# A change to a kernel

A Trainium2 kernel in Tile. Each change is traced through the code before it is run; then its result is given, and at the end why.

## The inputs

From the reference program:

~~~python
D_MODEL = 1024
BATCH = 1
SEQ = 1024
DEPTH = 2
HEAD_DIM = 64
N_MIXERS = 2
A_Q_HEADS = 16
A_KV_HEADS = 4
A_HALF_WINDOW = 128
B_GROUPS = ((128, 1), (512, 4), (2048, 16))
B_Q_HEADS = 8
B_KV_HEADS = 2
D_FF = -(-8 * D_MODEL // (3 * 256)) * 256
A_QKV = (A_Q_HEADS + 2 * A_KV_HEADS) * HEAD_DIM
B_QKV = len(B_GROUPS) * (B_Q_HEADS + 2 * B_KV_HEADS) * HEAD_DIM
A_OUT = A_Q_HEADS * HEAD_DIM
B_OUT = B_Q_HEADS * HEAD_DIM
N_A_LAYERS = (DEPTH + 1) // 2
N_B_LAYERS = DEPTH // 2
RMS_EPS = 1e-6
NEG = -1e30
kernel_name = "hybrid_window_dilated_alibi_encoder"
_drawn_inputs = setup_inputs
def setup_inputs(seed: int = 0) -> dict:
    key = jax.random.key(seed)
    ks = jax.random.split(key, 16)
    D = D_MODEL
    nrm = lambda k, shape, scale: jax.random.normal(k, shape, jnp.float32) * scale
    return {
        "x": nrm(ks[0], (BATCH, SEQ, D), 1.0),
        "c": nrm(ks[1], (BATCH, D), 1.0),
        "ada_w": nrm(ks[2], (DEPTH, D, 6 * D), 0.5 * D ** -0.5),
        "ada_b": nrm(ks[3], (DEPTH, 6 * D), 0.1),
        "norm_mix": 1.0 + nrm(ks[4], (DEPTH, D), 0.05),
        "norm_ffn": 1.0 + nrm(ks[5], (DEPTH, D), 0.05),
        "ffn_w_in": nrm(ks[6], (DEPTH, D, 2 * D_FF), D ** -0.5),
        "ffn_w_out": nrm(ks[7], (DEPTH, D_FF, D), D_FF ** -0.5),
        "a_w_in": nrm(ks[8], (N_A_LAYERS, D, A_QKV), D ** -0.5),
        "a_w_out": nrm(ks[9], (N_A_LAYERS, A_OUT, D), A_OUT ** -0.5),
        "a_sink": nrm(ks[10], (N_A_LAYERS, A_Q_HEADS), 0.5),
        "b_w_in": nrm(ks[11], (N_B_LAYERS, D, B_QKV), D ** -0.5),
        "b_w_out": nrm(ks[12], (N_B_LAYERS, B_OUT, D), B_OUT ** -0.5),
        "final_norm": 1.0 + nrm(ks[13], (D,), 0.05),
    }
def setup_inputs(seed=0):
    import zlib
    import numpy as np
    out = dict(_drawn_inputs(seed))
    spreads = {}
    factors = {'norm_mix': 5.23, 'a_sink': 64.0}
    for name, (base, spread) in spreads.items():
        noise = np.random.default_rng([zlib.crc32(name.encode()), seed]).standard_normal(out[name].shape)
        drawn = base * np.exp(spread * noise) if base else spread * noise
        out[name] = jnp.asarray(drawn.astype(out[name].dtype))
    for name, factor in factors.items():
        out[name] = (out[name] * factor).astype(out[name].dtype)
    return out
~~~

## The kernel

This version passes the check below. Parts that the changes do not touch are left out, as marked.

~~~python
from collections import deque
from contextlib import ExitStack
import concourse.bass as bass
import concourse.tile as tile
from concourse import mybir
F = mybir.dt.float32
R = mybir.dt.float32r
I32 = mybir.dt.int32
AF = mybir.ActivationFunctionType
ALU = mybir.AluOpType
AX = mybir.AxisListType
P = 128
D = 1024
KT = D // P
T = 1024
HT = 512
NF = 22
# ... lines 18 to 25 left out
V_NM, V_NF, V_FN, V_C, V_AB = 0, 16, 32, 40, 48
V_W = 144
N_FIRST = 6
# ... lines 29 to 31 left out
PRE_BUFS = 4, 1
PRE = (2,) * 14
PRE_LAG = 4
N_DVE = 5
A_BUFS = 2
RAW1 = 3
FILL_A = ((0, 1), (2, 1), (3, 6), (4.5, 6), (19, 62), (31, 120), (31.5, 121), (32, 136))
FILL_B = ((0, 38), (4, 47), (8, 56), (17, 76), (19, 81), (20, 98), (20.5, 98), (22, 100), (33, 143), (38, 158), (41.5, 192), (60, 214))
# ... lines 40 to 49 stand in the diff
WAITS = (0, 2, 2, 1)
FIRST_D = tuple((d, 1) for d in range(8))
N_MAX = max(n for _, n in FIRST_D)
def f32(ap):
    return ap.bitcast(F)
def halves(t):
    return slice(t * HT, (t + 1) * HT)
def head_rows(par):
    return slice(64 * par, 64 * par + 64), slice(64 - 64 * par, 128 - 64 * par)
def run(steps):
    for _ in steps:
        pass
class Trunk:
# ... lines 63 to 69 stand in the diff
        return self.tc.tile_pool(name=name, bufs=1, reuse_waits="tile")
    def psum(self, name):
        return self.tc.tile_pool(name=name, bufs=1, space=bass.MemoryType.PSUM, reuse_waits="tile")
    def setup(self):
        nc, ctx, a = self.nc, self.ctx, self.a
        self.const = ctx.enter_context(self.sb("const"))
        self.main = ctx.enter_context(self.sb("main"))
        self.psn = ctx.enter_context(self.psum("psn"))
        self.banks = deque([(self.psn, "d", 2)])
        self.wslots = deque([(self.main, 2)])
        self.norm_bank = self.bank
# ... lines 81 to 83 left out
        self.vec = c.tile([P, V_W], F, name="vec")
        self.ones = c.tile([P, P], F, name="ones")
        self.cond = c.tile([P, KT], F, name="cond")
        self.mod = c.tile([P, 2, 48], F, name="mod")
# ... lines 88 to 90 left out
        nc.sync.dma_start(self.vec, a["vec"])
        nc.vector.memset(self.ones, 1.0)
        nc.scalar.activation(self.cond, self.vec[:, V_C:V_C + KT], AF.Silu)
    def setup_late(self):
# ... lines 95 to 97 left out
        nc.gpsimd.tensor_scalar(self.sink[:, 1], self.sink[:, 0], -1.0, None, op0=ALU.mult)
    def ada_columns(self, layer, acc, tr, pool, cols):
        nc = self.nc
        n = acc.shape[1] // P
        nc.vector.transpose(tr, acc)
        red = pool.tile([P, 4 * n], F, name="ada_r", tag="ada_r", bufs=2)
        nc.vector.tensor_reduce(red, tr.rearrange("p (b j) -> p b j", j=32), axis=AX.X, op=ALU.add)
        yield
        ps = self.norm_bank()
        rv = red.rearrange("p (j b) -> p b j", b=4)
        for b in range(4):
            nc.tensor.matmul(ps[32 * b:32 * b + 32, 0:n], lhsT=self.cst[:, C_SEL:C_SEL + 32], rhs=rv[:, b], start=True, stop=True)
        bias = self.vec[:, V_AB + 48 * layer:V_AB + 48 * layer + 48]
        nc.vector.tensor_tensor(self.mod[:, layer, cols], ps[:, 0:n], bias[:, cols], op=ALU.add)
    def ada_gain(self, layer, j, k0, k1):
# ... lines 113 to 126 stand in the diff
                else:
                    nc.vector.scalar_tensor_tensor(acc, w, s, acc, op0=ALU.mult, op1=ALU.add)
# ... lines 129 to 153 stand in the diff
    def load_w(self, src, w):
        pool, n = self.raw[0]
        self.raw.rotate(1)
        raw = pool.tile([P, D], F, name="raw", tag="raw", bufs=n)
        self.nc.sync.dma_start(raw, src)
        self.split_w(w, raw)
        return w
    def fetch(self):
        key = self.plan.popleft()
        src = self.a[key[0]][key[1:]]
        pool, n = self.wslots[0]
        self.wslots.rotate(-1)
        self.ready.append((key, self.load_w(src, pool.tile([P, 2, D], R, name="w", tag="w", bufs=n))))
    def weight(self, *key):
        while len(self.ready) < len(self.wslots) and self.plan:
            self.fetch()
        got, w = self.ready.popleft()
# ... lines 171 to 177 stand in the diff
            nc.scalar.activation(ssq, x, AF.Square)
        else:
            tag, n = self.sq
            sq = pool.tile([P, HT], F, name="sq", tag=tag, bufs=n)
            nc.scalar.activation(sq, x, AF.Square)
            self.summed = nc.vector.tensor_tensor(ssq, ssq, sq, op=ALU.add).ins
    def rms(self, ssq, eng=None):
        nc = self.nc
        ps = self.norm_bank()
        for j in range(4):
            mm = nc.tensor.matmul(ps[:, j:j + 1], lhsT=ssq[:, j * P:(j + 1) * P], rhs=self.ones[:, 0:1], start=True, stop=True)
        self.norm_mm = [mm.ins]
        st = self.main.tile([P, 3, 4], F, name="st", tag="nst", bufs=2)
        v, y, t = st[:, 0], st[:, 1], st[:, 2]
        nc.scalar.activation(v, ps[:, 0:4], AF.Copy, bias=EPS, scale=1.0 / D)
        e = eng or nc.gpsimd
        e.tensor_scalar(y.bitcast(I32), v.bitcast(I32), -0.5, float(0x5F3759DF), op0=ALU.mult, op1=ALU.add)
        for _ in range(3):
            e.tensor_tensor(t, y, y, op=ALU.mult)
            if eng is nc.vector:
                e.scalar_tensor_tensor(t, t, -0.5, v, op0=ALU.mult, op1=ALU.mult)
                self.newton = e.scalar_tensor_tensor(y, t, 1.5, y, op0=ALU.add, op1=ALU.mult).ins
            else:
                e.tensor_tensor(t, t, v, op=ALU.mult)
                e.tensor_scalar(t, t, -0.5, 1.5, op0=ALU.mult, op1=ALU.add)
                e.tensor_tensor(y, y, t, op=ALU.mult)
        rb = self.norm_bank()
# ... lines 205 to 208 left out
    def htile(self, shape, dtype=R):
        return self.main.tile([P] + shape, dtype, name="h", tag="h", bufs=8)
    def modulate(self, x, k, rb, layer, j, pool, h, low="v"):
# ... lines 212 to 223 left out
        for _ in range(KT // 2):
# ... lines 225 to 227 left out
    def norm_half(self, xs, ssq, layer, j, pool, eng=None, lows="v" * KT):
# ... lines 229 to 233 left out
    def acc3(self, ps, w, x, first, last):
        mm = self.nc.tensor.matmul
        mm(ps, lhsT=w[0], rhs=x[0], start=first, stop=False)
        mm(ps, lhsT=w[0], rhs=x[1], start=False, stop=False)
        mm(ps, lhsT=w[1], rhs=x[0], start=False, stop=last)
    def project_steps(self, ps, w, h, n=KT):
# ... lines 240 to 244 left out
    def project(self, ps, w, h):
        run(self.project_steps(ps, w, h))
# ... lines 247 to 252 left out
    def weave(self, unit, first, second):
        got = None
        gens = deque(g for g in (second, first) if g is not None)
        n = 0
        while gens:
            g = gens.popleft()
            try:
                next(g)
                gens.append(g)
            except StopIteration as e:
                if g is first:
                    got = e.value
# ... lines 265 to 267 left out
        return got
# ... lines 269 to 277 left out
    def fill_step(self):
        self.made += 1
        with ExitStack() as es:
            if len(self.marks) > self.look:
                es.enter_context(self.tc.issue_after(self.marks[-1 - self.look]))
# ... lines 283 to 285 left out
                self.fill.popleft()
    def project_rows(self, ps, w, h, c):
        ws = [(v[:, 0, k], v[:, 1, k]) for v in w for k in range(v.shape[2])]
        for k in range(KT):
# ... lines 290 to 312 stand in the diff
        return pool.tile([P, HT], F, name="ps_d", tag=tag, bufs=n)
# ... lines 314 to 333 stand in the diff
            pss[gu, t] = self.bank()
        pair = [self.project_steps(pss[gu, t], ws[gu], h) for gu in range(2)]
        for _ in range(KT):
            for p in pair:
                next(p, None)
            yield
# ... lines 340 to 397 stand in the diff
        tiles = [att.tile([P, per, width], F, name="p", tag="p", bufs=np) for _ in range(4 // per)]
        pt = [p[:, g] for p in tiles for g in range(per)]
        for p in tiles if zero else ():
            nc.gpsimd.memset(p[:, :, zero], 0.0)
        for g in range(4):
# ... lines 403 to 405 left out
            self.marks.append(mm.ins)
            nc.vector.tensor_tensor_reduce(pt[g][:, lo:hi], ps[:, lo:hi], bias[g][:, lo:hi], -1.0,
                                           -NEG if sink is None else sink[1][:, g:g + 1],
                                           op0=ALU.add, op1=ALU.min, accum_out=n[:, g:g + 1])
            yield
        if sink is not None:
            st = att.tile([P, 2, 4], F, name="st", tag="st", bufs=6)
            e, r = st[:, 0], st[:, 1]
            nc.vector.tensor_tensor(e, sink[0], n, op=ALU.add)
# ... lines 415 to 419 left out
        nc.vector.tensor_tensor(l, l, e, op=ALU.add)
        nc.vector.reciprocal(r, l)
        for g in range(4):
            if g < 3:
                nc.vector.tensor_scalar(pt[g][:, lo:hi], pt[g][:, lo:hi], r[:, g:g + 1], None, op0=ALU.mult)
# ... lines 425 to 427 left out
    def weigh(self, psp, att, pt, chunks, out, low, par):
# ... lines 429 to 431 left out
        todo = []
# ... lines 433 to 448 left out
        for _ in range(WAITS[len(chunks)]):
# ... lines 450 to 457 left out
    def stack_q(self, ps, par, out, view=lambda ap: ap):
# ... lines 459 to 462 left out
    def bias_tiles(self, pool, dist, slopes, bufs, eng=None):
        bs = []
        for s in slopes:
            b = pool.tile([P, 384], F, name="bias", tag="bias", bufs=bufs)
            (eng or self.nc.gpsimd).tensor_scalar(b[:, 0:dist.shape[1]], dist, -s, None, op0=ALU.mult)
            bs.append(b)
        return bs
    def out_spill(self, t, d, ps, layer, x_src, x_dst, ssq, pool):
        nc = self.nc
        x = pool.tile([P, HT], F, name="xst", tag="t2", bufs=self.t2)
        nc.sync.dma_start(x, x_src[d, :, halves(t)])
        self.residual(x, ps, layer, 2, d)
        nc.sync.dma_start(x_dst[d], x)
        self.square(x, d, ssq, pool)
        got = self.att.tile([P, HT], F, name="xm", tag="q", bufs=16)
        nc.sync.dma_start(got, x_dst[d])
        return got
    def start(self):
# ... lines 481 to 483 left out
        self.kh = [att.tile([P, T], R, name=f"kh{i}") for i in range(4)]
        self.kl = [att.tile([P, T], R, name=f"kl{i}") for i in range(4)]
        self.vt = att.tile([P, 8, 4, P], R, name="vt")
        self.q = {}
        self.plan.extend(("a_w_q", 1, g) for g in range(4) if 6 + g >= N_FIRST)
        self.plan.extend(("a_w_k", j) for j in range(2))
        self.plan.extend(("a_w_q", p, g) for p in range(2) for g in range(4))
# ... lines 491 to 498 stand in the diff
        self.raw2 = self.raw2_es.enter_context(self.sb("raw2"))
        with self.sb("start") as st, self.sb("first") as sf, self.psum("ps_start") as psp:
            xs = [[], []]
            ssq1 = st.tile([P, HT], F, name="ssq1")
            def load_x(t, i):
                xs[t].append(self.htile([4, HT], F) if (t, i) == (1, 0) else st.tile([P, 4, HT], F, name="xs", tag="xs", bufs=2))
                for k in range(0, 4, 2):
                    nc.sync.dma_start(xs[t][i][:, k:k + 2], a["x"][4 * i + k:4 * i + k + 2, :, halves(t)].rearrange("k p q -> p k q"))
            def tiles(t):
                return [xs[t][k // 4][:, k % 4] for k in range(KT)]
            self.norm_bank = lambda: psp.tile([P, HT], F, name="ps_n", tag="n")
# ... lines 510 to 512 left out
            ssq = self.new_ssq(sf)
            for k in range(KT):
                self.square(tiles(0)[k], k, ssq, st)
            rb = self.rms(ssq, nc.vector)
            pss = [self.bank() for _ in range(2)] + [psp.tile([P, HT], F, name=f"ps{i}") for i in range(N_FIRST - 2)]
            h = [self.new_h()]
            wss, raws = [], []
            def load_ada(d0, n):
                ws = []
                for i in range(n):
                    w = self.htile([2 * D], F)
                    nc.sync.dma_start(w, a[f"ada_w0_{d0}"][:, 2 * i * D:2 * (i + 1) * D])
                    ws += [w[:, c:c + 2 * P * n] for c in range(0, 2 * D, 2 * P * n)]
                wss.append(ws)
                for d in range(d0, d0 + n):
                    raw = sf.tile([P, N_FIRST * P], F, name="raw1", tag="raw1", bufs=RAW1)
# ... lines 529 to 532 left out
            for ci, (d0, n) in enumerate(FIRST_D):
# ... lines 534 to 538 left out
                acc, acc2, pr = (sf.tile([P, 2 * P * N_MAX], F, name="acc0", tag=tag, bufs=A_BUFS)[:, 0:2 * P * n] for tag in ("acc0", "acc1", "acc2"))
# ... lines 540 to 565 left out
            for i in range(2):
                self.q_out_a(0, i, 0, pss[i])
            for j in range(2):
                self.k_out_a(j, 0, pss[2 + j])
            for i in range(4, N_FIRST):
                self.q_out_a((i - 2) // 4, (i - 2) % 4, 0, pss[i])
            self.raw = deque([(self.main, 1), (self.raw2, 1)])
            with self.tc.issue_after(self.loaded):
                for _ in range(2):
                    self.fetch()
                load_x(1, 1)
            for k in range(KT):
                self.square(tiles(1)[k], k, ssq1, st)
            h.append(self.norm_half(tiles(1), ssq1, 0, 0, st, lows=LOWS["start"]))
        return h
    def k_out_a(self, j, t, ps):
        nc = self.nc
        for par in range(2):
            own, other = head_rows(par)
            hd = self.kh[2 * j + par]
            nc.scalar.activation(hd[own, halves(t)], ps[own], AF.Copy)
            nc.scalar.activation(hd[other, halves(t)], ps[own], AF.Copy)
            low = self.kl[2 * j + par]
            self.evac = nc.vector.tensor_tensor(low[own, halves(t)], ps[own], f32(hd[own, halves(t)]), op=ALU.subtract).ins
            nc.gpsimd.tensor_copy(low[other, halves(t)], f32(low[own, halves(t)]))
    def q_out_a(self, p, g, t, ps):
        for par in range(2):
            o = self.att.tile([P, HT], R, name="q", tag="q", bufs=16)
            self.stack_q(ps, par, o)
# ... lines 595 to 601 stand in the diff
        self.banks = deque([(self.psn, "d", 2)])
        self.wslots = deque([(self.main, 2)])
        self.norm_bank = self.bank
        kh, kl, vt, q = self.kh, self.kl, self.vt, self.q
        x_mid = self.dram.tile([KT, P, HT], F, name="x_mid_a")
        def k_tile(j, t):
            ps = self.bank()
            self.project(ps, self.weight("a_w_k", j), h[t])
            self.k_out_a(j, t, ps)
        def v_tile(w, tb):
            ps = self.bank()[:, 0:256]
            self.project_rows(ps, w, h[tb // 4], slice((tb % 4) * P, (tb % 4) * P + P))
            pv = ps.rearrange("p (h d) -> p h d", d=64)
            nc.scalar.activation(vt[:, tb, :, 0:64], pv, AF.Copy)
            self.evac = nc.vector.tensor_tensor(vt[:, tb, :, 64:128], pv, f32(vt[:, tb, :, 0:64]), op=ALU.subtract).ins
        def q_tile(p, g, t):
            ps = self.bank()
            yield from self.project_steps(ps, self.weight("a_w_q", p, g), h[t])
            self.q_out_a(p, g, t, ps)
        with self.raw2_es, sb("pre_w") as prew, sb("pre") as pre:
            self.norm_bank = lambda: psp.tile([P, HT], F, name="ps_n", tag="o", bufs=2)
            self.banks += [(psp, tag, 2) for tag in BANKS_A]
            bg = self.ada_steps(0, (2, 3, 4), pre, *PRE_BUFS)
            self.ada_pe = PRE_PE
            w = prew.tile([P, 3, KT, 256], R, name="wv")[:, 0:2]
            todo = deque(PRE)
            done = []
            def step():
                done.append(self.evac)
                with ExitStack() as s:
                    if len(done) > PRE_LAG:
                        s.enter_context(self.tc.issue_after(done[-1 - PRE_LAG]))
                    for _ in range(todo.popleft()):
                        next(bg, None)
# ... lines 636 to 652 left out
        self.banks = deque([(self.psn, "d", 2)])
        self.norm_bank = self.bank
        wp, wk = (es.enter_context(sb(n)) for n in ("probs_a", "work_a"))
        self.raw = deque([(self.main, 1)])
# ... lines 657 to 680 left out
        def out_0(d):
            ps = self.bank()
            yield from out_proj(ps, d, oTs[0])
            if d == 0:
                spill["ssq"] = self.new_ssq(wk)
                spill["x"] = []
            spill["x"].append(self.out_spill(0, d, ps, layer, x_src, x_mid, spill["ssq"], wk))
            if d == KT - 1:
                spill["h"] = self.norm_half(spill["x"], spill["ssq"], layer, 1, wk)
# ... lines 690 to 692 left out
        pend = deque()
        for i, (t, hd, b) in enumerate(units):
            if i % 16 == 0:
                oTs.append([[self.htile([4, HT]) for _ in range(2)] for _ in range(2)])
# ... lines 697 to 703 left out
            pend.append((hd, b, pt, oTs[t]))
        while self.fill:
            self.fill_step()
        while pend:
# ... lines 708 to 714 stand in the diff
            nc.sync.dma_start(self.xs[0][k], x_mid[k])
        self.ffn_more()
        ssq = self.new_ssq(self.pool)
        for d in range(KT):
            ps = self.bank()
            run(out_proj(ps, d, oTs[1]))
            x = self.xs[1][d]
            nc.sync.dma_start(x, x_src[d, :, halves(1)])
# ... lines 723 to 732 stand in the diff
            self.plan.extend(("b_w_q", 2, g) for g in range(4))
        self.plan.extend([("b_w_k", 1)] * 2 + [("b_w_q", 1, g) for g in range(4)])
# ... lines 735 to 743 stand in the diff
        dram = self.dram
        vd = dram.tile([T, 3, 2, P], F, name="vd")
        qd = dram.tile([3, 4, 2, P, T], F, name="qd")
        od = [None, dram.tile([P, 4, T], F, name="od1"), dram.tile([P, 4, 2, HT], F, name="od2")]
        sd = [[dram.tile([2, 64, 64], F, name=f"sd{t}_{i}") for i in range(3)] for t in range(2)]
        ad = [[dram.tile([8, HT], F, name=f"ad{t}_{i}") for i in range(3)] for t in range(2)]
        es = ExitStack()
        psp = es.enter_context(self.psum("psb"))
        self.banks = deque([(self.psn, "d", 2)])
        self.wslots = deque([(self.main, 2)])
        self.norm_bank = self.bank
        kp = es.enter_context(sb("att_b"))
        self.raw = deque([(self.main, 1), (kp, 1)])
# ... lines 757 to 767 left out
        def part(gi, t, ap):
            if gi == 0:
                return ap[:, halves(t)]
# ... lines 771 to 786 left out
        def v_tile(w, tb, pool):
# ... lines 788 to 790 left out
            vs = pool.tile([P, 6, P], R, name="vs", tag="vs", bufs=2)
            nc.scalar.activation(vs[:, :, 0:64], pv, AF.Copy)
            nc.vector.tensor_tensor(vs[:, :, 64:128], pv, f32(vs[:, :, 0:64]), op=ALU.subtract)
            nc.sync.dma_start(vd[tb * P:(tb + 1) * P].rearrange("p g h d -> p (g h) d"), f32(vs))
        def q_tile(gi, g, t):
            ps = self.bank()
            yield from self.project_steps(ps, self.weight("b_w_q", gi, g), h[t])
            for par in range(2):
                o = kp.tile([P, HT], R, name="qo", tag="qo", bufs=3)
                n = (1, 4, 16)[gi]
                self.stack_q(ps, par, o if gi == 0 else o.rearrange("p (r i) -> p r i", r=n), view(gi))
                nc.sync.dma_start(qd[gi, g, par, :, halves(t)], f32(o))
        self.banks += [(psp, tag, 2) for tag in BANKS_B]
        with sb("pre_b") as pre:
            raws = [pre.tile([P, 768], F, name="rawv", tag="rawv", bufs=4) for _ in range(4)]
            w = []
            for t in range(2):
                run(k_tile(2, t))
# ... lines 809 to 811 left out
                for g in range(4):
                    run(q_tile(2, g, t))
                    if t == 0:
                        w.append(pre.tile([P, 2, 768], R, name=f"wv{g}"))
                        self.split_w(w[g], raws[g])
                if t == 0:
                    w = [x.rearrange("p s (k f) -> p s k f", f=384) for x in w]
# ... lines 819 to 825 stand in the diff
            src = vd[:, gi, kv]
            if gi == 0:
                nc.sync.dma_start(f32(v[:, 1:8]), src[64:T - 64].rearrange("(c p) d -> p c d", p=P))
                nc.sync.dma_start(f32(v[0:64, 0]), src[T - 64:T] if t else src[0:64])
                nc.gpsimd.memset(f32(v[64:128, 0]), 0.0)
# ... lines 831 to 838 left out
        def first(gi, kv, u, q2, bias, v):
            kh, kl = ks[gi]
            lo, hi, k0, bo, zero = 0, 256, 0, 0, None
            if gi == 0:
                lo, hi = (64 if u == 0 else 0), (192 if u == 7 else 256)
                k0 = u * P - 64
                chunks = [(lo, v[:, u], P), (P, v[:, (u + 1) % 8], P)]
                zero = slice(192, 256) if u == 7 else None
            elif gi == 1:
# ... lines 848 to 850 left out
                chunks = [(j * P, v[:, u // 2 * 2 + j], P) for j in range(2)]
                zero = slice(0, 64) if u % 2 else slice(192, 256)
            else:
                hi, k0 = P, u * P
                chunks = [(0, v[:, u], P)]
# ... lines 856 to 896 left out
        def alphas(t):
# ... lines 898 to 900 left out
            wt = wk.tile([64, 3, 64], F, name="wt", tag="wt", bufs=1)
# ... lines 902 to 921 left out
        def out_load(t, i):
            if t == 0:
                x = self.htile([2, 2, HT], F)
                got = [x[:, 0], x[:, 1]]
            else:
                got = [tile2(wk, *c) for c in (("q2", 2), ("pp", 3))[i:i + 1] * 2]
# ... lines 928 to 934 left out
        def combine_load(t, i):
            got = out_load(t, i)
            rest = (("p", 3),) * 3 if t == 1 and i == 0 else (("pp", 3), ("v", 2), ("v", 2))
# ... lines 938 to 942 left out
        def combine(t, i, got):
# ... lines 944 to 946 left out
            for j in range(2):
                g = 2 * i + j
                o2, o3, *al = (x[:, j] for x in got)
                s, w2, w3 = (wk.tile([P, HT], F, name=n, tag="t2", bufs=self.t2) for n in ("s", "w2", "w3"))
# ... lines 951 to 991 left out
        got = {}
        for i, (gi, kv, u) in enumerate(units):
# ... lines 994 to 1008 left out
            pend.append((gi, kv, u) + self.weave(i, first(gi, kv, u, q2, bias, v), second(*pend.popleft()) if len(pend) > 1 else None))
# ... lines 1010 to 1014 left out
            elif i == 33:
                stat_out(0, 0)
                alphas(0)
                got[0] = combine_load(0, 0)
            elif i in (35, 37):
                combine(0, (i - 35) // 2, got[0])
                if i == 35:
                    got[0] = combine_load(0, 1)
# ... lines 1023 to 1027 left out
        alphas(1)
        got = [combine_load(1, 0)]
        while pend:
            run(second(*pend.popleft()))
        got.append(combine_load(1, 1))
# ... lines 1033 to 1045 stand in the diff
            ps = self.bank()
            run(out_proj(ps, d, oTs[1]))
            x = self.xs[1][d]
            nc.sync.dma_start(x, x_src[d, :, halves(1)])
# ... lines 1050 to 1057 stand in the diff
        if self.layers[0] == 0:
            h = self.start()
        else:
            h = self.start_plain()
        x_src = a["x"]
        for n, layer in enumerate(self.layers):
            early = (self.layer_a if layer == 0 else self.layer_b)(h, x_src)
            last = n == len(self.layers) - 1
            h, self.ys = [], []
            x_src = None if last else self.dram.tile([KT, P, T], F, name="xd")
            def finish(t, ssq):
                if last:
                    rb = self.rms(ssq, nc.vector if t else None)
                    self.ys += [lambda k=k, rb=rb: final(t, k, rb) for k in range(KT)]
                    if t == 1:
                        with self.tc.issue_after(self.newton):
                            for y in self.ys:
                                y()
                else:
                    h.append(self.norm_half(self.xs[t], ssq, self.layers[n + 1], 0, self.pool, nc.vector, "v" * KT if t else LOWS["b_start"]))
                    for k in range(KT):
                        nc.sync.dma_start(x_src[k, :, halves(t)], self.xs[t][k])
            def final(t, k, rb):
# ... lines 1081 to 1087 stand in the diff
        nc, a = self.nc, self.a
        self.plan_b()
        self.setup_late()
        h = []
        with self.sb("startp") as st:
            run(self.ada_steps(1, range(6), st))
            for t in range(2):
                ssq = self.new_ssq(st)
                xs = [st.tile([P, HT], F, name=f"xs{t}_{k}") for k in range(KT)]
                for k in range(KT):
                    nc.sync.dma_start(xs[k], a["x"][k, :, halves(t)])
                    self.square(xs[k], k, ssq, st)
                h.append(self.norm_half(xs, ssq, 1, 0, st))
# ... lines 1101 to 1114 left out
def _arrays(np, i):
    c = np.ascontiguousarray
    def cols(w, idx):
# ... lines 1118 to 1165 left out
~~~

## The check

Each version is built for the chip and then run in the instruction-level simulator with its race detector on. The run must end, and the outputs must be finite and agree with the reference within bounds. A version can fail by a data race, a semaphore race, a deadlock, NaN or inf, wrong values, a read of memory that it has not written, or a refusal by the build. The simulator fills memory that was never written with NaN and refuses most reads of bytes that still belong to an earlier tile. Tile gives a tile its slot at its first write; tiles of one tag take their slots in the order in which the code first writes them, while other ready work may be reordered; a deadlock over slots is found when the kernel is built. The race detector takes semaphore waits and drains, with what follows from them, as order. Queue order serves between TensorE's matmuls and transposes, except in the row-tile case below; on another engine it does not order a compute instruction's write after an earlier compute instruction's read, whatever the distance. It also counts as data races, when nothing orders them, two engines on one PSUM bank and 32-partition quadrant, reads included; two matmuls from different row tiles of one tiling mode into one bank and quadrant; and two Pool instructions in which different Q7 cores both read or both write the same 16 partitions, the cores being counted from each operand's start partition. A wait on an engine's compute instruction covers its earlier compute instructions. Most reads of SBUF or PSUM bytes last written under another tensor's name are refused, padding included.

## Change 1, to the kernel above

~~~diff
--- before.py
+++ after.py
@@ -40,10 +40,13 @@
 BANKS_A, BANKS_B = "", "to"
 COMB = "vvvpvp", "vvpvvv"
 LOOK_A, LOOK_B = 3, 4
-EARLY_A = 3
-ORDER_A = "x0 raw act act2 wo aux t2 x1"
-ORDER_B = "t2 raw act act2 aux x0 wo x1"
-FFN_T2, FFN_SQ = 3, 2
+EARLY = 2
+ORDER_A = "x0 raw act wo aux t2 x1 w4 hx"
+ORDER_B = "t2 raw act aux x0 wo x1 w4 hx"
+FFN_T2 = 4
+SUMS = 2
+ACTS = 4
+BG_STEPS = 10
 LAST_N = 0, 0, 0, 0, 1, 1, 1, 2
 SUMS_AT = 2, 5
 LOWS = dict(start="pppvpppv", a_half1="vpvvpvvp", b_start="ppppvvvv", b_half0="vvvvpppp", b_half1="vvvpvvvp")
@@ -63,7 +66,7 @@
     def __init__(self, ctx, tc, a, out, layers=(0, 1)):
         self.tc, self.nc, self.a, self.out, self.layers = tc, tc.nc, a, out, layers
         self.ctx = ctx
-        self.t2, self.sq = 3, ("t2", 3)
+        self.t2, self.sq, self.ssq = 3, ("t2", 3), ("ssq", 1)
         self.plan, self.ready = deque(), deque()
         self.ada_pe = False
     def sb(self, name):
@@ -113,14 +116,14 @@
         off = (V_NF if j else V_NM) + 8 * layer
         self.nc.vector.scalar_tensor_tensor(self.gain[:, layer, j, k0:k1], self.mod[:, layer, 24 * j + 8 + k0:24 * j + 8 + k1], 1.0,
                                             self.vec[:, off + k0:off + k1], op0=ALU.add, op1=ALU.mult)
-    def ada_steps(self, layer, chunks, pool, bufs=2, abufs=1):
+    def ada_steps(self, layer, chunks, pool, bufs=2, abufs=1, width=D):
         nc = self.nc
         rest = iter(())
-        for c in chunks:
-            acc = pool.tile([P, D], F, name="ada_acc", tag="ada_acc", bufs=abufs)
+        for c0 in [c * D + e for c in chunks for e in range(0, D, width)]:
+            acc = pool.tile([P, width], F, name="ada_acc", tag="ada_acc", bufs=abufs)
             for k in range(KT):
-                w = pool.tile([P, D], F, name="ada_w", tag="ada_w", bufs=bufs)
-                nc.sync.dma_start(w, self.a["ada_w"][layer, k * P:(k + 1) * P, c * D:(c + 1) * D])
+                w = pool.tile([P, width], F, name="ada_w", tag="ada_w", bufs=bufs)
+                nc.sync.dma_start(w, self.a["ada_w"][layer, k * P:(k + 1) * P, c0:c0 + width])
                 s = self.cond[:, k:k + 1]
                 if k == 0:
                     nc.vector.tensor_scalar(acc, w, s, None, op0=ALU.mult)
@@ -129,25 +132,25 @@
                 if k == ADA_LATE:
                     run(rest)
                 yield
-            rest = self.ada_end(layer, c, acc, pool, bufs)
+            rest = self.ada_end(layer, c0 // P, acc, pool, bufs)
             next(rest)
             yield
         run(rest)
-    def ada_end(self, layer, c, acc, pool, bufs):
+    def ada_end(self, layer, j0, acc, pool, bufs):
+        n = acc.shape[1] // P
+        cols = slice(j0, j0 + n)
         if self.ada_pe:
             yield
             ps = self.norm_bank()
-            for j in range(KT):
+            for j in range(n):
                 self.nc.tensor.matmul(ps[:, j:j + 1], lhsT=acc[:, j * P:(j + 1) * P], rhs=self.ones[:, 0:1], start=True, stop=True)
-            cols = slice(8 * c, 8 * c + 8)
-            self.nc.vector.tensor_tensor(self.mod[:, layer, cols], ps[:, 0:KT], self.vec[:, V_AB + 48 * layer:V_AB + 48 * layer + 48][:, cols], op=ALU.add)
-            if c in (1, 4):
-                self.ada_gain(layer, c // 3, 0, KT)
-            return
-        tr = pool.tile([P, D], F, name="ada_t", tag="ada_w", bufs=bufs)
-        yield from self.ada_columns(layer, acc, tr, pool, slice(8 * c, 8 * c + 8))
+            self.nc.vector.tensor_tensor(self.mod[:, layer, cols], ps[:, 0:n], self.vec[:, V_AB + 48 * layer:V_AB + 48 * layer + 48][:, cols], op=ALU.add)
+        else:
+            tr = pool.tile([P, n * P], F, name="ada_t", tag="ada_w", bufs=bufs)
+            yield from self.ada_columns(layer, acc, tr, pool, cols)
+        c = j0 // 8
         if c in (1, 4):
-            self.ada_gain(layer, c // 3, 0, KT)
+            self.ada_gain(layer, c // 3, j0 % 8, j0 % 8 + n)
     def split_w(self, w, raw):
         self.nc.scalar.activation(w[:, 0], raw, AF.Copy)
         self.nc.gpsimd.tensor_tensor(w[:, 1], raw, f32(w[:, 0]), op=ALU.subtract)
@@ -171,7 +174,8 @@
         assert got == key, (got, key)
         return w
     def new_ssq(self, pool):
-        return pool.tile([P, HT], F, name="ssq", tag="ssq", bufs=1)
+        tag, n = self.ssq
+        return pool.tile([P, HT], F, name="ssq", tag=tag, bufs=n)
     def square(self, x, k, ssq, pool):
         nc = self.nc
         if k == 0:
@@ -290,23 +294,23 @@
             self.acc3(ps, (h[k][0][:, c], h[k][1][:, c]), ws[k], k == 0, k == KT - 1)
     def residual(self, x, ps, layer, c, d):
         self.nc.vector.scalar_tensor_tensor(x, ps, self.mod[:, layer, c * 8 + d:c * 8 + d + 1], x, op0=ALU.mult, op1=ALU.add)
-    def ffn_begin(self, layer, name, n_act, order):
-        self.layer, self.n_act = layer, n_act
+    def ffn_begin(self, layer, name, order):
+        self.layer = layer
         self.fes = ExitStack()
         pools = {n: self.fes.enter_context(self.sb(n + "_" + name)) for n in order.split()}
-        self.pool, praw, self.pact, self.pact2, self.paux, px0, self.pwo, px1 = (pools[n] for n in ("t2", "raw", "act", "act2", "aux", "x0", "wo", "x1"))
+        self.pool, praw, self.pact, self.paux, px0, self.pwo, px1, self.pw4, self.phx = (pools[n] for n in ("t2", "raw", "act", "aux", "x0", "wo", "x1", "w4", "hx"))
         self.psf = self.fes.enter_context(self.psum("psf_" + name))
-        self.t2, self.sq = FFN_T2, ("sq", FFN_SQ)
-        self.raw = deque([(self.main, 1), (praw, 1)])
+        self.t2, self.sq, self.ssq = FFN_T2, ("t2", FFN_T2), ("sum", SUMS)
+        self.raw = deque([(self.main, 1), (praw, 2), (praw, 2)])
         self.wslots = deque([(self.main, 2)])
-        self.banks = deque([(self.psf, "d", 6)])
+        self.banks = deque([(self.psf, "b", 6), (self.psf, "b", 6), (self.psf, "b", 6), (self.psn, "d", 2)])
         self.norm_bank = lambda: self.psn.tile([P, HT], F, name="ps_d", tag="d", bufs=2)
         self.xs = [[pool.tile([P, HT], F, name=f"x{t}_{k}") for k in range(KT)] for t, pool in enumerate((px0, px1))]
         self.hf = [None, None]
-        self.acts, self.wos = {}, {}
+        self.acts = {}
         self.bg = None
     def ffn_more(self):
-        self.wslots = deque([(self.main, 2)] * 2 + [(self.paux, 1)])
+        self.wslots = deque([(self.main, 2)] * 2)
     def bank(self):
         pool, tag, n = self.banks[0]
         self.banks.rotate(-1)
@@ -314,20 +318,20 @@
     def step(self):
         if self.bg is not None:
             next(self.bg, None)
-    def act_tile(self, f):
-        if f not in self.acts:
-            pool, n = (self.pact2, 1) if f % self.n_act == 3 else (self.pact, 3)
-            self.acts[f] = pool.tile([P, 2, T], R, name="act", tag="act", bufs=n)
-        return self.acts[f]
+    def act_tile(self, f, t):
+        if (f, t) not in self.acts:
+            self.acts[f, t] = self.pact.tile([P, 2, HT], R, name="act", tag="act", bufs=ACTS)
+        return self.acts[f, t]
+    def split_act(self, f, t, u):
+        act = self.act_tile(f, t)
+        self.nc.scalar.activation(act[:, 0], u, AF.Copy)
+        self.nc.vector.tensor_tensor(act[:, 1], u, f32(act[:, 0]), op=ALU.subtract)
     def swiglu(self, f, t, gate, up):
         nc = self.nc
-        act = self.act_tile(f)
         s = self.pool.tile([P, HT], F, name="silu", tag="t2", bufs=self.t2)
         nc.scalar.activation(s, gate, AF.Silu)
-        u = self.pool.tile([P, HT], F, name="u", tag="t2", bufs=self.t2)
-        nc.vector.tensor_tensor(u, s, up, op=ALU.mult)
-        nc.scalar.activation(act[:, 0, halves(t)], u, AF.Copy)
-        nc.vector.tensor_tensor(act[:, 1, halves(t)], u, f32(act[:, 0, halves(t)]), op=ALU.subtract)
+        nc.vector.tensor_tensor(up, s, up, op=ALU.mult)
+        self.split_act(f, t, up)
     def up_steps(self, layer, f, h, pss, t):
         ws = [self.weight("ffn_w_in", layer, f, gu) for gu in range(2)]
         for gu in range(2):
@@ -340,58 +344,166 @@
     def up_early(self, layer, spill):
         spill["up"] = {}
         yield from self.up_steps(layer, 0, spill["h"], spill["up"], 0)
-    def up(self, f, ts=(0, 1)):
+    def up(self, f, t):
         pss = {}
-        if len(ts) == 1:
-            run(self.up_steps(self.layer, f, self.hf[ts[0]], pss, ts[0]))
-        else:
-            for gu in range(2):
-                w = self.weight("ffn_w_in", self.layer, f, gu)
-                for t in ts:
-                    pss[gu, t] = ps = self.bank()
-                    self.project(ps, w, self.hf[t])
-                    self.step()
-        for t in ts:
-            self.swiglu(f, t, pss[0, t], pss[1, t])
-        if 1 in ts:
-            self.wos[f] = self.pwo.tile([P, 2, D], R, name="wo", tag="wo", bufs=3)
-            self.load_w(self.a["ffn_w_out"][self.layer, f * P:(f + 1) * P, :], self.wos[f])
-    def down(self, fs, finish=None):
+        run(self.up_steps(self.layer, f, self.hf[t], pss, t))
+        self.swiglu(f, t, pss[0, t], pss[1, t])
+    def joined(self, h):
+        x = self.pool.tile([P, HT], F, name="hj", tag="t2", bufs=self.t2)
+        self.nc.vector.tensor_tensor(x, f32(h[0]), f32(h[1]), op=ALU.add)
+        return x
+    def split_h(self, h, x):
+        self.nc.scalar.activation(h[0], x, AF.Copy)
+        self.nc.vector.tensor_tensor(h[1], x, f32(h[0]), op=ALU.subtract)
+    def h_sums(self):
+        nc = self.nc
+        h0, h1 = self.hf
+        n = KT // 2
+        v = nc.vector.tensor_tensor
+        ts = {}
+        for i in (1, 2, 4):
+            tiles = [self.phx.tile([P, 2, 2, HT], R, name="hx", tag="hx", bufs=6) for _ in range(2)]
+            ts[i] = [(x[:, j, 0], x[:, j, 1]) for x in tiles for j in range(2)]
+        for k in range(n):
+            x, y = self.joined(h0[k]), self.joined(h1[k])
+            v(y, y, x, op=ALU.subtract)
+            self.split_h(ts[1][k], y)
+            x = self.joined(h1[k + n])
+            v(x, x, y, op=ALU.subtract)
+            self.split_h(ts[2][k], x)
+            y = self.joined(h0[k + n])
+            v(y, y, x, op=ALU.subtract)
+            self.split_h(ts[4][k], y)
+        self.hb = {"11": h0[:n], "21": h0[n:], "22": h1[n:], 1: ts[1], 2: ts[2], 4: ts[4]}
+    def h_last(self):
+        nc = self.nc
+        v = nc.vector.tensor_tensor
+        n = KT // 2
+        h1 = self.hf[1]
+        for k in range(n):
+            x, y = self.joined(h1[k + n]), self.joined(h1[k])
+            v(x, x, y, op=ALU.subtract)
+            self.split_h(h1[k], x)
+        self.hb[3] = h1[:n]
+    def seven(self, f, gu, use):
+        nc = self.nc
+        v = nc.vector.tensor_tensor
+        r = []
+        for i in range(2):
+            pool, n = self.raw[0]
+            self.raw.rotate(1)
+            r.append(pool.tile([P, D], F, name="raw", tag="raw", bufs=n))
+            nc.sync.dma_start(r[i], self.a["ffn_w_in"][self.layer, f + i, gu])
+        (a11, a12), (a21, a22) = ((x[:, 0:HT], x[:, HT:D]) for x in r)
+        def wt():
+            return self.main.tile([P, 2, D], R, name="w", tag="w", bufs=2)
+        w1 = wt()
+        self.split_w(w1, r[0])
+        w4 = self.pw4.tile([P, 2, HT], R, name="w4", tag="w4", bufs=2)
+        self.split_w(w4, a22)
+        v(a11, a11, a21, op=ALU.subtract)
+        v(a21, a21, a22, op=ALU.add)
+        v(a22, a22, a11, op=ALU.subtract)
+        v(a12, a12, a22, op=ALU.subtract)
+        w2 = wt()
+        self.split_w(w2, r[1])
+        w3 = wt()
+        self.split_w(w3, r[0])
+        def product(w, c, b):
+            ps = self.psf.tile([P, HT], F, name="ps_b", tag="b", bufs=6)
+            for k in range(KT // 2):
+                cc = slice(c * HT + k * P, c * HT + k * P + P)
+                self.acc3(ps, (w[:, 0, cc], w[:, 1, cc]), self.hb[b][k], k == 0, k == KT // 2 - 1)
+            return ps
+        def room():
+            return self.pool.tile([P, HT], F, name="sum", tag="sum", bufs=SUMS)
+        u = room()
+        nc.scalar.activation(u, product(w1, 0, "11"), AF.Copy)
+        c11 = product(w1, 1, "21")
+        v(c11, c11, u, op=ALU.add)
+        use(0, 0, c11)
+        v(u, product(w2, 1, 2), u, op=ALU.add)
+        p5 = product(w2, 0, 1)
+        u4 = room()
+        v(u4, p5, u, op=ALU.add)
+        c12 = product(w3, 1, "22")
+        v(c12, c12, u4, op=ALU.add)
+        use(0, 1, c12)
+        v(u, product(w3, 0, 3), u, op=ALU.add)
+        v(p5, p5, u, op=ALU.add)
+        use(1, 1, p5)
+        c21 = product(w4, 0, 4)
+        v(c21, c21, u, op=ALU.add)
+        use(1, 0, c21)
+    def gates(self, f):
+        got = {}
+        def use(i, t, ps):
+            got[i, t] = s = self.pool.tile([P, HT], F, name="silu", tag="t2", bufs=self.t2)
+            self.nc.scalar.activation(s, ps, AF.Silu)
+        self.seven(f, 0, use)
+        return got
+    def ups(self, f, got):
+        def use(i, t, ps):
+            self.nc.vector.tensor_tensor(ps, ps, got[i, t], op=ALU.mult)
+            self.split_act(f + i, t, ps)
+        self.seven(f, 1, use)
+    def load_wo(self, f, e, pool, tag, bufs):
+        pr, n = self.raw[0]
+        self.raw.rotate(1)
+        raw = pr.tile([P, D], F, name="raw", tag="raw", bufs=n)
+        self.nc.sync.dma_start(raw.rearrange("p (i d) -> p i d", i=2),
+                               self.a["ffn_w_out"][self.layer, f * P:(f + 2) * P, e * HT:(e + 1) * HT].rearrange("(i p) d -> p i d", p=P))
+        w = pool.tile([P, 2, D], R, name="w" if tag == "w" else "wo", tag=tag, bufs=bufs)
+        self.split_w(w, raw)
+        return w
+    def down_tile(self, f, wo, t, d):
+        ps = self.bank()
+        for i in range(2):
+            c = slice(i * HT + d % 4 * P, i * HT + d % 4 * P + P)
+            act = self.acts[f + i, t]
+            self.acc3(ps, (wo[:, 0, c], wo[:, 1, c]), (act[:, 0], act[:, 1]), i == 0, i == 1)
+        self.residual(self.xs[t][d], ps, self.layer, 5, d)
+    def down(self, f):
+        for e in range(2):
+            wo = self.load_wo(f, e, self.pwo, "wo", 1)
+            for t in range(2):
+                for d in range(4 * e, 4 * e + 4):
+                    self.down_tile(f, wo, t, d)
+    def down_last(self, f, finish):
+        wos = [self.load_wo(f, 0, self.pwo, "wo", 1), self.load_wo(f, 1, self.main, "w", 2)]
         for t in range(2):
-            ssq = self.new_ssq(self.pool) if finish else None
+            ssq = self.new_ssq(self.pool)
             for d in range(KT):
-                dd = slice(d * P, (d + 1) * P)
-                ps = self.bank()
                 with ExitStack() as es:
-                    if finish and t == 1 and d in SUMS_AT:
+                    if t == 1 and d in SUMS_AT:
                         es.enter_context(self.tc.issue_after(self.norm_mm[SUMS_AT.index(d)]))
-                    for f in fs:
-                        act, wo = self.acts[f], self.wos[f]
-                        self.acc3(ps, (wo[:, 0, dd], wo[:, 1, dd]), (act[:, 0, halves(t)], act[:, 1, halves(t)]), f == fs[0], f == fs[-1])
-                self.residual(self.xs[t][d], ps, self.layer, 5, d)
-                if finish:
-                    self.square(self.xs[t][d], d, ssq, self.pool)
-                    with self.tc.issue_after(self.summed):
-                        for y in self.ys[:LAST_N[d]]:
-                            y()
-                    del self.ys[:LAST_N[d]]
-            if finish:
-                if t == 1:
-                    self.norm_bank = self.bank
-                finish(t, ssq)
+                    self.down_tile(f, wos[d // 4], t, d)
+                self.square(self.xs[t][d], d, ssq, self.pool)
+                with self.tc.issue_after(self.summed):
+                    for y in self.ys[:LAST_N[d]]:
+                        y()
+                del self.ys[:LAST_N[d]]
+            if t == 1:
+                self.norm_bank = self.bank
+            finish(t, ssq)
     def plan_up(self, layer, *fs):
         self.plan.extend(("ffn_w_in", layer, f, gu) for f in fs for gu in range(2))
     def ffn(self, early, finish):
-        todo = []
-        blocks = [[0]] + [[f, f + 1] for f in range(1, NF - 3, 2)] + [[NF - 3, NF - 2, NF - 1]]
-        prev = None
-        for blk in blocks:
-            for i, f in enumerate(blk):
-                self.up(f, (1,) if f < early else (0, 1))
-                if i == 0 and prev:
-                    self.down(prev)
-            prev = blk
-        self.down(prev, finish)
+        self.h_sums()
+        for f in range(early):
+            self.up(f, 1)
+        self.h_last()
+        self.banks = deque([(self.psn, "d", 2)])
+        for f in range(0, early - 2, 2):
+            self.down(f)
+        for f in range(early, NF, 2):
+            got = self.gates(f)
+            self.down(f - 2)
+            self.ups(f, got)
+            for _ in range(BG_STEPS):
+                self.step()
+        self.banks = deque([(self.psf, "b", 6), (self.psf, "b", 6), (self.psf, "b", 6), (self.psn, "d", 2)])
+        self.down_last(NF - 2, finish)
     def probs(self, psp, att, qs, kh, kl, lo, hi, bias, sink, n, l, width, bufs, zero=None):
         nc = self.nc
         per, np = bufs
@@ -491,8 +603,8 @@
         self.plan.extend(("a_w_out", d) for d in range(KT))
         self.plan_up(0, 0)
         self.plan.extend(("a_w_out", d) for d in range(KT))
-        self.plan_up(0, *range(1, EARLY_A))
-        self.plan_up(0, *range(NF))
+        self.plan_up(0, *range(1, EARLY))
+        self.plan_up(0, *range(EARLY))
         if 1 in self.layers:
             self.plan_b()
         self.raw2_es = ExitStack()
@@ -595,7 +707,7 @@
             self.q[(p, g, par, t)] = o
     def layer_a(self, h, x_src):
         nc, a, sb = self.nc, self.a, self.sb
-        self.t2, self.sq = 4, ("t2", 4)
+        self.t2, self.sq, self.ssq = 4, ("t2", 4), ("ssq", 1)
         layer = 0
         es = ExitStack()
         psp = es.enter_context(self.psum("psa"))
@@ -708,7 +820,7 @@
             run(second(*pend.popleft()))
         es.close()
         self.kqv.close()
-        self.ffn_begin(layer, "a", 3, ORDER_A)
+        self.ffn_begin(layer, "a", ORDER_A)
         self.hf[0] = spill["h"]
         self.swiglu(0, 0, *(spill["up"][gu, 0] for gu in range(2)))
         for k in range(KT):
@@ -723,10 +835,10 @@
             self.residual(x, ps, layer, 2, d)
             self.square(x, d, ssq, self.pool)
         self.hf[1] = self.norm_half(self.xs[1], ssq, layer, 1, self.pool, lows=LOWS["a_half1"])
-        for f in range(1, EARLY_A):
-            self.up(f, (0,))
-        run(self.ada_steps(0, (5,), self.paux))
-        return EARLY_A
+        for f in range(1, EARLY):
+            self.up(f, 0)
+        run(self.ada_steps(0, (5,), self.paux, 1, width=HT))
+        return EARLY
     def plan_b(self):
         for t in range(2):
             self.plan.append(("b_w_k", 2))
@@ -735,9 +847,9 @@
         self.plan.extend([("b_w_q", 0, g) for g in range(4)] + [("b_w_k", 0)] * 2)
         self.plan.extend([("b_w_q", gi, g) for gi in (1, 0) for g in range(4)])
         self.plan.extend(("b_w_out", d) for d in range(4))
-        self.plan_up(1, 0, 1, 2)
+        self.plan_up(1, *range(EARLY))
         self.plan.extend(("b_w_out", d) for d in range(4))
-        self.plan_up(1, 3, *range(NF))
+        self.plan_up(1, *range(EARLY))
     def layer_b(self, h, x_src):
         nc, a, sb = self.nc, self.a, self.sb
         layer = 1
@@ -819,7 +931,7 @@
                 for tb in range(4 * t, 4 * t + 4):
                     v_tile(w, tb, pre)
         self.banks = deque([(self.psn, "d", 2)])
-        self.t2, self.sq = 3, ("t2", 3)
+        self.t2, self.sq, self.ssq = 3, ("t2", 3), ("ssq", 1)
         wk = es.enter_context(sb("work_b"))
         def v_load(gi, kv, t):
             v = wk.tile([P, 8, P], R, name="v", tag="v", bufs=2)
@@ -1033,13 +1145,13 @@
         for i in range(2):
             combine(1, i, got[i])
         es.close()
-        self.ffn_begin(layer, "b", 4, ORDER_B)
+        self.ffn_begin(layer, "b", ORDER_B)
         self.hf[0] = spill["h"]
         self.swiglu(0, 0, *(spill["up"][gu, 0] for gu in range(2)))
         for k in range(KT):
             nc.sync.dma_start(self.xs[0][k], spill["x"][k])
-        for f in (1, 2):
-            self.up(f, (0,))
+        for f in range(1, EARLY):
+            self.up(f, 0)
         self.ffn_more()
         ssq = self.new_ssq(self.pool)
         for d in range(KT):
@@ -1050,8 +1162,7 @@
             self.residual(x, ps, layer, 2, d)
             self.square(x, d, ssq, self.pool)
         self.hf[1] = self.norm_half(self.xs[1], ssq, layer, 1, self.pool, nc.vector, LOWS["b_half1"])
-        self.up(3, (0,))
-        return 4
+        return EARLY
     def run(self):
         nc, a = self.nc, self.a
         self.setup()
@@ -1081,7 +1192,7 @@
                 x = self.xs[t][k]
                 nc.vector.scalar_tensor_tensor(x, x, self.vec[:, V_FN + k:V_FN + k + 1], rb, op0=ALU.mult, op1=ALU.mult)
                 nc.sync.dma_start(self.out[k, :, halves(t)], x)
-            self.bg = None if last else self.ada_steps(self.layers[n + 1], (1, 0, 2, 3, 4, 5), self.paux)
+            self.bg = None if last else self.ada_steps(self.layers[n + 1], (1, 0, 2, 3, 4, 5), self.paux, 1, width=HT)
             self.ffn(early, finish)
             self.fes.close()
     def start_plain(self):
~~~

### Trace

1. Hunks in order.
 - Constants: `EARLY = 2`, `FFN_T2 = 4`, `SUMS = 2`, `ACTS = 4`, `BG_STEPS = 10`, and the pool orders.
 - `self.ssq` becomes a (tag, count) pair, used in `new_ssq`.
 - `ada_steps` takes `width` and works on column slices from `c0`; `ada_end` takes `j0`, which is `c0 // P`.
 - `ffn_begin`: pools `w4` and `hx`; PSUM tag `b` with 6 banks beside `psn` `d` with 2; three raw slots.
 - Acts become [P,2,512] tiles keyed (f,t), 4 slots.
 - `swiglu` multiplies in PSUM, in place.
 - New: `split_act`, `joined`, `split_h`, `h_sums`, `h_last`, `seven`, `gates`, `ups`, `load_wo`, `down_tile`, `down_last`; `down` is rewritten.
 - `ffn` has a new loop, and `step()` calls move there.
 - Plans are shortened to `EARLY`. `self.bg` uses one buffer and `width=HT`.

2. Algebra of `seven`. In order, `a11` becomes A11-A21, `a21` becomes A21+A22, `a22` becomes A21+A22-A11, and `a12` becomes A12 minus that. `w1` and `w4` are split before these writes, `w2` and `w3` after. So w1 = A11|A12, w4 = A22, w2 = S1|S2, w3 = S3|S4. `h_sums` gives hb[1] = B12-B11, hb[2] = B22-hb[1], hb[4] = B21-hb[2]; `h_last` gives hb[3] = B22-B12. Then u = P1; c11 = P2+P1; u = P6+P1; u4 = P5+u; c12 = P3+u4; u += P7; p5 += u; c21 = A22·hb[4]+u. These are the four outputs of the seven-product form, with its last sign absorbed in hb[4]. The arithmetic is right if the weight row is k-major, as `c * HT + k * P` takes it; the line confirming that layout is left out.

3. Is `h1` overwritten too early? `h_last` writes h1[0:4] after `self.up(f, 1)` for f = 0 and 1, the last users of the plain values. "22" uses h1[4:8], which stays. The six `hx` tiles fill six slots and every [j, hi/lo] part is written by `split_h`. No early overwrite.

4. PSUM operands. `v(c11, c11, u)`, `v(u4, p5, u)`, `tensor_tensor(up, s, up)` and the multiply in `ups` each have one PSUM and one SBUF input; PSUM outputs are fp32. The Trainium skill's PSUM page allows at most one PSUM tensor input to a VectorE instruction and 4-byte writes, so these are legal. GpSimd's `split_w` touches only `raw`, `a22` and w tiles, all SBUF.

5. Acts. Before the loop (0,0), (1,0), (0,1), (1,1) occupy 4 slots. Trip f=2: `gates(2)` makes no act, `down(0)` reads all four, `ups(2)` writes (2,0), (2,1), (3,1), (3,0) into the released slots. Trip f=12: `down(10)` frees, `ups(12)` fills. Trip f=20: `down(18)`, `ups(20)`, then `down_last(20)`. No shortage.

6. Tag `t2`: the four silu tiles held from `gates` to `ups` fill the 4 slots. Nothing between them (`down`) asks for `t2`. In `h_sums` four tiles per trip suffice. Tag `sum`: u and u4 use two; the ssq tiles of `down_last` follow them.

7. Could `w` deadlock? `ffn_more` gives `len(self.wslots)` = 2, so the final `weight` call of `up(1, 1)` in layer 0 also fetches ("b_w_k", 2). That tile keeps one of the two main `w` slots until layer 1. One slot remains: w2 waits for w1's two products, w3 for w2's two. Those need PSUM for P1, c11, P6 and p5, four of six `b` banks, and earlier holders are consumed by earlier code. The matmuls of w1 do not depend on w2 or w3, nor those of w2 on w3. It is serial, with no cycle. Raw picks rotate over three distinct slots, and r0, r1 are two of them.

8. Plan order. Layer 0 consumes up 0, eight `a_w_out`, up 1, then 0 and 1 for t=1; the plan has the same order. Layer 1 plans 0 and 1 before the second `b_w_out`, and the code does `up(1, 0)` before `out_proj`. The assert in `weight` holds on the printed lines.

9. Background steps. Does `self.bg` finish inside `ffn`? Before the change the step was inside `for t in ts`, so each f from 3 to 21 gave 2×2 = 4 steps: 19×4 = 76. The old generator had 6 chunks × (8+1) = 54 yields plus one final `next`, 55 in all. It finished.

10. After the change: `for c0 in [c * D + e for c in chunks for e in range(0, D, width)]` with width 512 yields 6×2 = 12 slices. Each has eight yields in `for k in range(KT)` and one after `next(rest)`: 12×9 = 108 yields, and a 109th `next` for `run(rest)`. The calls: `for f in range(early, NF, 2)` is f = 2, 4, ..., 20, ten trips, each with `for _ in range(BG_STEPS)`: 100 calls. `up_steps`, `gates`, `ups` and `down` contain no `self.step()`.

11. Where does it stop? Chunk order is (1, 0, 2, 3, 4, 5). 99 calls cover eleven slices; the eleventh is chunk 5's first half. The 100th does k=0 of the twelfth, c0 = 5·1024+512, j0 = 44. Its accumulation and `ada_end` never run, so mod[:, 1, 44:48] gets no write. The eleventh slice's `rest` (columns 40 to 43) also remains unrun unless `ADA_LATE` is 0; that value is left out.

12. Could something else complete it? `down_last` has no step, and after `self.ffn(early, finish)` comes `self.fes.close()`, which closes the `paux` pool the generator allocates from. The printed `run` does not drain it. For the last layer `self.bg = None`. The other `ada_steps(1, range(6), st)` is in `start_plain`, taken only when layers begin at 1. `project_steps` is partly hidden, but step 9 shows that the old count needed no hidden call.

13. Who reads those columns? In layer 1 `down_tile` calls `self.residual(self.xs[t][d], ps, self.layer, 5, d)`, which reads mod[:, 1, 40+d]. For d = 4 to 7 that is 44 to 47. The first such read is in `down(0)` of layer 1, e = 1. `mod` lies in `const`, the first pool entered, so no earlier tile wrote those bytes: the read meets memory never written, on every schedule.

14. Remaining places. `down_last` takes SUMS_AT entries as before. `load_wo` index i·512 + (d%4)·128 matches its [i, d] loading. The total SBUF space cannot be formed because several tiles are left out.

15. Weighing: the algebra, slots and banks close on printed lines. The background generator is certain to be short, by 9 calls, and layer 1's FFN residual scale is read unwritten. The forecast is a read of never-written memory; NaN in the output is the nearest alternative label.

Verdict before the run: it reads memory that it has not written, or goes out of bounds (chance of passing: 8 in 100).

### Result

The version read memory that it had not written, or went out of bounds.

~~~text
RuntimeError: Attempt to read data for sbuf tensor mod_70 (id: 10) accessed memory that's uninitialized
~~~

## Trying a fix

Steps 10 to 13 of the trace found this. `mod_70` is the `mod` tile; `BG_STEPS = 10` makes 100 of the 109 calls, leaving its columns 44 to 47 of layer 1 unwritten for `residual`. The repair must supply nine more; eleven a trip keeps them spread over `ffn`.

~~~diff
--- before.py
+++ after.py
@@ -47,5 +47,5 @@
 SUMS = 2
 ACTS = 4
-BG_STEPS = 10
+BG_STEPS = 11
 LAST_N = 0, 0, 0, 0, 1, 1, 1, 2
 SUMS_AT = 2, 5
~~~

Ten trips now make 110 calls, one more than the 109 that write every column of `mod` for layer 1; the spare one meets `next(self.bg, None)`. No tile or slot count changes, and the steps keep their place after `ups`. The stopped run may have hidden a race or a value error in the feed-forward part of layer 1, whose pool order differs from layer 0's. That leaves a moderate risk. Chance of passing: 85 in 100.

The patched version passed the check.

The pass confirms that 110 calls carry the generator past its last columns in time for layer 1, and that no race or wrong value was hidden behind the stop; the patched version was not run on a chip. The patch cures the fault, because the missing columns are now computed. It gives up no part of the change. One spare call remains, and no printed line drains the generator if the counts change again.

## Why change 1 failed

The rule comes from the check: bytes must be written before they are read. A generator that is stepped by a fixed count writes only what its calls reach, and nothing printed finishes it before `self.fes.close()`. The earlier loop was protected by surplus calls rather than by a drain.

The fault is real on a chip too: the code scales the FFN output by bytes that were never computed.

The trace in hindsight. Steps 10 and 11 decided it, and the shortfall recounts correctly, as does the surplus in step 9. Step 12's search for another writer closed the escape. Step 11 rested on the left-out `ADA_LATE` only for columns 40 to 43, and handled it as a condition. If that value is not 0, the first unwritten read comes at d = 0, before the columns step 13 follows; the message does not tell which. Step 12 inferred that the hidden part of `project_steps` makes no step call, and the failure agrees.

To carry over. When a change splits a background generator into more slices, or moves its step calls or changes their number, recount the yields, including the last call that finishes the tail, against the calls made. Then check that the calls or a drain finish it before the first reader.
